# Hybrid gated recurrence and convolution layer over prompt and sample tokens

A Trainium2 kernel in Tile, and a series of changes to it. Each change is traced through the code, then its result is given.

The kernel lays its input and branch matmuls out as a list of `Unit`s. Each unit runs 24 float32r matmuls (weights and activations split into high and low parts) into one of three `ps_mm` banks and is then evacuated. While these run, `at_time` hangs the steps of the recurrence (`Hgrn`), the convolution (`Conv`) and the layer norm (`LnGroup`) on later units, so that VectorE, ScalarE and GpSimd work beside TensorE. Heads exchange data through DRAM tiles such as `g_dr` and `cv_dr`, and a last phase in pool `p3` does the output projection, the gate and the final norm. Tile supplies the waits from the accesses of each tile, so what the code must get right is the order in which it issues steps that share a buffer.

## The inputs

The reference program's inputs, by name, type and shape:

~~~text
x_prompt: float32 [1, 2048, 1024]
x_sample: float32 [8, 8, 1024]
state_hgrn: float32 [1, 8, 8, 128, 128]
state_conv: float32 [1, 8, 30, 1024]
p_prompt: float32 [1, 1, 2048, 256]
p_sample: float32 [1, 8, 8, 256]
lb_param: float32 [1, 1024]
norm_mix: float32 [1, 1024]
w_in: float32 [1, 1024, 9216]
b_in: float32 [1, 9216]
gnorm_a: float32 [1, 1024]
w_br_a: float32 [1, 1024, 1024]
conv_w: float32 [1, 31, 1024]
conv_b: float32 [1, 1024]
ln_g: float32 [1, 1024]
ln_b: float32 [1, 1024]
w_br_b: float32 [1, 1024, 1024]
w_o: float32 [1, 1024, 1024]
w_ple: float32 [1, 256, 1024]
w_ple_gate: float32 [1, 1024, 1024]
norm_ple: float32 [1, 1024]
norm_final: float32 [1024]
~~~

## The kernel

This version passes the check below. Parts that the changes do not touch are left out, as marked.

~~~python
import bisect
from contextlib import ExitStack
import concourse.bass as bass
import concourse.tile as tile
from concourse import mybir
from concourse._compat import with_exitstack
from concourse.masks import make_identity
F32 = mybir.dt.float32
F32R = mybir.dt.float32r
I32 = mybir.dt.int32
AF = mybir.ActivationFunctionType
ALU = mybir.AluOpType
PSUM = bass.MemoryType.PSUM
DRAM = bass.MemoryType.DRAM
P = 128
KB = 8
D = 1024
NH = 8
SEQ = 2048
NS = 64
T = SEQ + NS
HALF = 1024
G = 512
CW = 31
EPS = 1e-6
UNIT_OF = {"q": 0, "f": 1, "v": 2, "za": 3, "ga": 4, "gb": 5, "zb": 6, "ma": 7, "mb": 8}
def view(t, off, dims):
    return bass.AP(t.tensor, t.offset + off, [list(t.ap[0])] + [list(d) for d in dims])
def f32(ap):
    return ap.bitcast(F32)
@with_exitstack
def tile_hybrid_step(
# ... lines 33 to 38 left out
):
    nc = tc.nc
    ctx.enter_context(tc.manual_schedule())
    x_s2 = x_sample.rearrange("b t d -> (b t) d")
    p_s2 = p_sample[0].rearrange("b t d -> (b t) d")
    y_s2 = y_s.rearrange("b t d -> (b t) d")
    dram = ctx.enter_context(tc.tile_pool(name="dram", bufs=1, space=DRAM))
    g_dr = dram.tile([D, T], F32, name="g_dr")
    cv_dr = dram.tile([D, T], F32, name="cv_dr")
    zb_dr = dram.tile([D, T], F32, name="zb_dr")
    ma_dr = dram.tile([D, T], F32, name="ma_dr")
    mb_dr = dram.tile([D, T], F32, name="mb_dr")
    am_dr = dram.tile([D, T], F32, name="am_dr")
    mgh_dr = dram.tile([D, T], F32, name="mgh_dr")
    mgl_dr = dram.tile([D, T], F32, name="mgl_dr")
    const = ctx.enter_context(tc.tile_pool(name="const", bufs=1))
    xres = ctx.enter_context(tc.tile_pool(name="xres", bufs=1))
    st12 = ExitStack()
    wp = st12.enter_context(tc.tile_pool(name="wp", bufs=3))
    stg = st12.enter_context(tc.tile_pool(name="stg", bufs=6))
    ps_mm = st12.enter_context(tc.tile_pool(name="ps_mm", bufs=3, space=PSUM))
    st1 = ExitStack()
    c1 = st1.enter_context(tc.tile_pool(name="c1", bufs=1))
    h2 = st1.enter_context(tc.tile_pool(name="h2", bufs=2))
    h1 = st1.enter_context(tc.tile_pool(name="h1", bufs=1))
    xp = st1.enter_context(tc.tile_pool(name="xp", bufs=3))
    sm = st1.enter_context(tc.tile_pool(name="sm", bufs=4))
    ps_1 = st1.enter_context(tc.tile_pool(name="ps_1", bufs=1, space=PSUM))
    ident = const.tile([P, P], F32, name="ident")
    make_identity(nc, ident)
    vrow = xp.tile([P, P], F32, tag="xt", name="vrow", bufs=4)
    nc.sync.dma_start(out=vrow[0:72], in_=b_in[0].rearrange("(r c) -> r c", c=P))
    for i, vec in enumerate((norm_mix, gnorm_a, conv_b, ln_g, ln_b, norm_ple, lb_param)):
        nc.sync.dma_start(out=vrow[72 + 8 * i:80 + 8 * i], in_=vec[0].rearrange("(r c) -> r c", c=P))
    vcol = const.tile([P, P], F32, name="vcol")
    tr = ps_1.tile([P, G], F32, tag="tr", name="tr")
    nc.tensor.transpose(tr[:, 0:P], vrow, ident)
    nc.vector.tensor_copy(vcol, tr[:, 0:P])
    def bias(kind, j):
        c = UNIT_OF[kind] * 8 + j
        return vcol[:, c:c + 1]
    def vc(i, j):
        c = 72 + 8 * i + j
        return vcol[:, c:c + 1]
    NMIX, GNA, CB, LNG, LNB, NPLE, LBP = range(7)
    mhalf = const.tile([P, 1], F32, name="mhalf")
    nc.vector.memset(mhalf, -0.5)
    epst = const.tile([P, 1], F32, name="epst")
    nc.vector.memset(epst, EPS)
    onest = const.tile([P, P], F32, name="onest")
    nc.vector.memset(onest, 1.0 / D)
    lbv = c1.tile([P, NH], F32, name="lbv")
    oml = c1.tile([P, NH], F32, name="oml")
    lbt = vcol[:, 72 + 8 * LBP:80 + 8 * LBP]
    lmx = c1.tile([P, NH], F32, name="lmx")
# ... lines 94 to 101 left out
    cw_r = xp.tile([CW, D], F32, tag="xt", name="cw_r", bufs=4)
    nc.sync.dma_start(out=cw_r, in_=conv_w[0])
    cw = c1.tile([P, KB, 32], F32, name="cw")
    tr = ps_1.tile([P, G], F32, tag="tr", name="tr")
# ... lines 106 to 108 left out
    dmask = c1.tile([P, 32], F32, name="dmask")
# ... lines 110 to 112 left out
    for h in (1, 2, 4, 8, 16):
        nb = 16 // h
        red = c1.tile([P, 16], F32, name="red", tag="red", bufs=2)
# ... lines 116 to 118 left out
        m = c1.tile([P, 16], I32, name=f"lmask{h}")
# ... lines 120 to 122 left out
    smask = c1.tile([NS, 8], F32, name="smask")
    nc.vector.tensor_reduce(
        out=smask, in_=ident[0:NS, 0:NS].rearrange("p (b i) -> p b i", i=8), axis=mybir.AxisListType.X, op=ALU.add)
    lvl = [c1.tile([P, 2, 576], F32, name=f"lvl{i}") for i in range(2)]
    for t in lvl:
        nc.gpsimd.memset(t, 0.0)
    at = c1.tile([P, 4, P], F32, name="at")
    at_s = c1.tile([NS, NS], F32, name="at_s")
    qm = c1.tile([P, 8, NS], F32, name="qm")
    for t in (at, at_s, qm):
        nc.gpsimd.memset(t, 0.0)
    s_all = c1.tile([P, NH, P], F32, name="s_all")
    tails = c1.tile([P, NH, 30], F32, name="tails")
    nc.gpsimd.memset(tails, 0.0)
    d32p = ps_1.tile([P, 5, 96], F32, name="d32p")
    nc.vector.memset(d32p, 0.0)
    units = []
    clock = [0.0]
    class Unit:
        def __init__(self, n, block, xs, c0, evac, extra=0.0):
            self.n, self.block, self.xs, self.c0, self.evac = n, block, xs, c0, evac
            self.pre, self.post = [], []
            self.i = len(units)
            units.append(self)
            clock.append(clock[-1] + n / 512.0 + extra)
    blocks = []
    class Block:
        def __init__(self, src):
            self.src = src
            self.i = len(blocks)
            self.raw = self.hi = self.lo = None
            blocks.append(self)
    def load_raw(b):
        b.raw = wp.tile([P, KB, P], F32, tag="raw", name="raw", bufs=2)
        nc.sync.dma_start(out=b.raw, in_=b.src.rearrange("(k p) c -> p k c", p=P))
    def split_w(b):
        b.hi = wp.tile([P, KB, P], F32R, tag="whi", name="whi")
        b.lo = wp.tile([P, KB, P], F32R, tag="wlo", name="wlo")
        nc.scalar.activation(out=b.hi, in_=b.raw, func=AF.Copy)
        nc.vector.tensor_tensor(out=b.lo, in0=b.raw, in1=f32(b.hi), op=ALU.subtract)
        b.raw = None
    X = {}
    def x_alloc(slot):
        cap = (512, 576)[slot]
        X[slot] = (xres.tile([P, KB, cap], F32R, tag=f"x{slot}h", name=f"x{slot}h"),
                   xres.tile([P, KB, cap], F32R, tag=f"x{slot}l", name=f"x{slot}l"))
    xt = {}
    def x_load(b):
        n = P if b < 16 else NS
        t = xp.tile([P, D], F32, tag="xt", name="xt", bufs=4)
        xt[b] = t
        src = x_prompt[0, b * P:(b + 1) * P, :] if b < 16 else x_s2
        nc.sync.dma_start(out=t[0:n], in_=src)
    def x_norm(b):
        n = P if b < 16 else NS
        t = xt[b]
        ss = sm.tile([P, 2], F32, tag="xss", name="xss")
        for e in range(2):
            junk = h1.tile([P, G], F32, tag="kt", name="junk")
            nc.scalar.activation(out=junk[0:n], in_=t[0:n, e * G:(e + 1) * G], func=AF.Square, accum_out=ss[0:n, e:e + 1])
        rs = sm.tile([P, 1], F32, tag="xrs", name="xrs")
        nc.gpsimd.tensor_tensor(out=rs[0:n], in0=ss[0:n, 0:1], in1=ss[0:n, 1:2], op=ALU.add)
# ... lines 185 to 187 left out
    def x_transpose(slot, bs, pool_tags):
        xh, xl = X[slot]
        bs4 = [b for b in bs if b < 16]
        for k in range(KB):
            pool, tag = pool_tags[k % len(pool_tags)]
            pt = pool.tile([P, G], F32, tag=tag, name="xtr")
# ... lines 194 to 200 left out
    def x_transpose_sample(slot, pool_tags):
        xh, xl = X[slot]
        pool, tag = pool_tags[0]
        pt = pool.tile([P, G], F32, tag=tag, name="xtr")
# ... lines 205 to 211 left out
    todo = []
    def at_time(t, fn, where="post"):
        todo.append((t, len(todo), where, fn))
    s_state = {}
    class Hgrn:
        def __init__(self, j, tok0, smp):
            self.j, self.tok0, self.smp = j, tok0, smp
            self.n = 576 if smp else 512
            self.m = 5 if smp else 4
            self.kq = self.rp = self.v = self.za = None
        def alloc_kq(self):
            if self.kq is None:
                self.kq = h2.tile([P, 2, 576], F32, tag="kq", name="kq")
                self.rp = h2.tile([P, 2, 576], F32, tag="rp", name="rp")
                nc.gpsimd.memset(self.rp[:, 0, 0:self.n], 1.0)
        def evac_f(self, ps, o, n):
            self.alloc_kq()
            nc.scalar.activation(out=self.rp[:, 1, o:o + n], in_=ps[:, 0:n], func=AF.Sigmoid, bias=bias("f", self.j))
        def evac_q(self, ps, o, n):
            nc.scalar.activation(out=self.kq[:, 1, o:o + n], in_=ps[:, 0:n], func=AF.Silu, bias=bias("q", self.j))
        def evac_v(self, ps, o, n):
            if o == 0:
                self.vt = h1.tile([P, 576], F32, tag="vt", name="vt")
            nc.scalar.activation(out=self.vt[:, o:o + n], in_=ps[:, 0:n], func=AF.Identity, bias=bias("v", self.j))
        def evac_za(self, ps, o, n):
            if o == 0:
                self.za = h2.tile([P, 576], F32, tag="za", name="za")
            nc.scalar.activation(out=self.za[:, o:o + n], in_=ps[:, 0:n], func=AF.Silu, bias=bias("za", self.j))
        def v_turn(self):
            self.v = h2.tile([P, 4, P], F32, tag="v", name="v")
            pt = ps_1.tile([P, G], F32, tag="tr", name="vtr")
            for c in range(4):
                nc.tensor.transpose(pt[:, P * c:P * (c + 1)], self.vt[:, P * c:P * (c + 1)], ident)
            nc.scalar.activation(out=self.v, in_=pt.rearrange("p (c d) -> p c d", c=4), func=AF.Copy)
        def v_turn_sample(self):
            self.vs = h1.tile([NS, P], F32, tag="vs", name="vs")
            pt = ps_1.tile([P, G], F32, tag="tr", name="vtr")
            nc.tensor.transpose(pt[0:NS, 0:P], self.vt[:, 512:576], ident)
            nc.scalar.activation(out=self.vs, in_=pt[0:NS, 0:P], func=AF.Copy)
            self.s0 = xp.tile([P, 8, P], F32, tag="xt", name="s0", bufs=4)
            nc.sync.dma_start(out=self.s0, in_=state_hgrn[0, :, self.j].rearrange("b k v -> k b v"))
            self.vm = xp.tile([NS, 8, P], F32, tag="xt", name="vm", bufs=4)
            nc.gpsimd.tensor_tensor(
                out=self.vm, in0=self.vs.unsqueeze(1).broadcast_to([NS, 8, P]),
                in1=smask.unsqueeze(2).broadcast_to([NS, 8, P]), op=ALU.mult)
        def prep(self):
            n, j = self.n, self.j
            f = self.rp[:, 1, 0:n]
            nc.vector.tensor_scalar(
                out=f, in0=f, scalar1=oml[:, j:j + 1], scalar2=lbv[:, j:j + 1], op0=ALU.mult, op1=ALU.add)
            nc.scalar.activation(out=self.kq[:, 0, 0:n], in_=f, func=AF.Identity, scale=-1.0, bias=1.0)
            nc.vector.tensor_scalar(out=f, in0=f, scalar1=1e-30, scalar2=None, op0=ALU.max)
        def grow(self, h):
            n = self.n if h <= 4 else 512
            nb = n // (2 * h)
            io = view(self.rp, 0, [[576 + h, 2], [2 * h, nb], [1, h]])
            tt = view(self.rp, 576 + 2 * h - 1, [[-h, 2], [2 * h, nb], [0, h]])
            nc.vector.tensor_tensor(out=io, in0=io, in1=tt, op=ALU.mult)
        def decay(self, h):
            n = self.n if h <= 4 else 512
            nb = n // (2 * h)
            lv = lvl[h.bit_length() % 2]
            if h == 1:
                o, a, b = (view(t, 577, [[2, n // 2]]) for t in (lv, self.kq, self.rp))
            else:
                o, a, b = (view(t, 0, [[576 + h, 2], [2 * h, nb], [1, h]]) for t in (lv, self.kq, self.rp))
            nc.vector.tensor_tensor(out=o, in0=a, in1=b, op=ALU.mult)
        def chunks(self, h):
            for c in range(4):
                yield c, 4
            if self.smp and h <= 4:
                yield 4, 2
        def mm_diag(self):
            for c, nq in self.chunks(0):
                for b in range(nq):
                    o = P * c + 32 * b
                    nc.tensor.matmul(
                        d32p[32 * b:32 * b + 32, c, 0:32], lhsT=self.kq[:, 0, o:o + 32], rhs=self.kq[:, 1, o:o + 32],
                        start=True, stop=True)
        def mm_level(self, h):
            lv = lvl[h.bit_length() % 2]
            kk = self.kq if h == 1 else lv
            if h == 16:
                self.ab = ps_1.tile([P, 4, P], F32, tag="ab", name="ab")
            if h <= 16:
                dst, s = (self.ab, 0) if h == 16 else (d32p, 16 + 16 * h.bit_length())
                for c, nq in self.chunks(h):
                    for b in range(nq):
                        o = P * c + 32 * b
                        nc.tensor.matmul(
                            dst[32 * b:32 * b + 32, c, s:s + 16], lhsT=kk[:, 0, o:o + 32],
                            rhs=lv[:, 1, o:o + 32].rearrange("p (a e i) -> p a e i", e=2, i=h)[:, :, 1, :],
                            start=True, stop=True)
            else:
                for c in range(4):
                    for b in range(64 // h):
                        o = 2 * h * b
                        nc.tensor.matmul(
                            self.ab[o:o + h, c, o + h:o + 2 * h], lhsT=lv[:, 0, P * c + o:P * c + o + h],
                            rhs=lv[:, 1, P * c + o + h:P * c + o + 2 * h], start=True, stop=True)
        def evac_diag(self):
            m = self.m
            self.d32 = h1.tile([P, 5, 32], F32, tag="d32", name="d32")
            nc.vector.tensor_tensor(
                out=self.d32[:, 0:m], in0=d32p[:, 0:m, 0:32], in1=dmask.unsqueeze(1).broadcast_to([P, m, 32]),
                op=ALU.mult)
        def evac_level(self, h):
            m = 4 if h > 4 else self.m
            nb = 16 // h
            src = (view(self.ab, 0, [[P, 4], [16, 1], [1, 16]]) if h == 16 else
                   view(d32p, 16 + 16 * h.bit_length(), [[96, m], [h, nb], [1, h]]))
            nc.vector.copy_predicated(
                view(self.d32, h, [[32, m], [2 * h, nb], [1, h]]),
                view(lmask[h], 0, [[0, m], [h, nb], [1, h]]),
                src)
        def gather(self):
            for b in range(4):
                r = slice(32 * b, 32 * b + 32)
# ... lines 330 to 335 left out
            if self.smp:
                for b in range(2):
                    r = slice(32 * b, 32 * b + 32)
                    nc.scalar.activation(out=at_s[r, r], in_=self.d32[r, 4, :], func=AF.Copy)
        def final(self):
            n = self.n
            nc.vector.tensor_tensor(
                out=self.kq[:, :, 0:n], in0=self.kq[:, :, 0:n], in1=self.rp[:, :, 0:n], op=ALU.mult)
            if self.smp:
                nc.vector.tensor_copy(
                    view(qm, 0, [[72, 8], [1, 8]]), self.kq[:, 1, 512:576].rearrange("p (b i) -> p b i", i=8))
        def k_turn(self):
            self.kt = h1.tile([P, 4, P], F32, tag="kt", name="kt")
            pt = ps_1.tile([P, G], F32, tag="tr", name="ktr")
            for c in range(4):
                nc.tensor.transpose(pt[:, P * c:P * (c + 1)], self.kq[:, 0, P * c:P * (c + 1)], ident)
            nc.scalar.activation(out=self.kt, in_=pt.rearrange("p (c d) -> p c d", c=4), func=AF.Copy)
        def k_turn_sample(self):
            self.kts = h1.tile([NS, P], F32, tag="kts", name="kts")
            pt = ps_1.tile([P, G], F32, tag="tr", name="ktr")
            nc.tensor.transpose(pt[0:NS, 0:P], self.kq[:, 0, 512:576], ident)
            nc.scalar.activation(out=self.kts, in_=pt[0:NS, 0:P], func=AF.Copy)
        def mm_kv(self):
            self.kv = ps_1.tile([P, 4, P], F32, tag="kv", name="kv")
            for c in range(4):
                nc.tensor.matmul(self.kv[:, c, :], lhsT=self.kt[:, c, :], rhs=self.v[:, c, :], start=True, stop=True)
        def chain(self):
            j = self.j
            prev = s_state.get(j)
            st = h2.tile([P, 4, P], F32, tag="st", name="st")
# ... lines 366 to 381 left out
        def mm_o(self):
            self.o = ps_1.tile([P, 4, P], F32, tag="o", name="o")
            for c in range(4):
                last = self.s[c] is None
                nc.tensor.matmul(self.o[:, c, :], lhsT=at[:, c, :], rhs=self.v[:, c, :], start=True, stop=last)
                if not last:
                    nc.tensor.matmul(
                        self.o[:, c, :], lhsT=self.kq[:, 1, P * c:P * (c + 1)], rhs=self.s[c], start=False, stop=True)
        def norm(self, o, n, m):
            ss = sm.tile([P, 4], F32, tag="oss", name="oss")
            on = h1.tile([P, 4, P], F32, tag="on", name="on")
            for c in range(m):
                nc.scalar.activation(out=on[0:n, c, :], in_=o[0:n, c, :], func=AF.Square, accum_out=ss[0:n, c:c + 1])
            rs = sm.tile([P, 4], F32, tag="ors", name="ors")
# ... lines 396 to 399 left out
            for c in range(m):
                nc.scalar.activation(out=on[0:n, c, :], in_=o[0:n, c, :], func=AF.Copy, scale=rs[0:n, c:c + 1])
            return on
        def norm_o(self):
            self.on = self.norm(self.o, P, 4)
        def turn_o(self):
            j, t0 = self.j, self.tok0
            pt = ps_1.tile([P, G], F32, tag="tr", name="otr")
            for c in range(4):
                nc.tensor.transpose(pt[:, P * c:P * (c + 1)], self.on[:, c, :], ident)
            g = stg.tile([P, 576], F32, tag="st", name="gst")
# ... lines 411 to 413 left out
        def sample_o(self):
            self.os = ps_1.tile([P, 4, P], F32, tag="o", name="os")
            o = self.os[0:NS, 0, :]
            nc.tensor.matmul(o, lhsT=at_s, rhs=self.vs, start=True, stop=False)
            for b in range(8):
                nc.tensor.matmul(o, lhsT=qm[:, b, :], rhs=self.s0[:, b, :], start=False, stop=(b == 7))
        def sample_state(self):
            j = self.j
            dl = self.rp[:, 1, 512:576].rearrange("p (b i) -> p b i", i=8)[:, :, 7:8]
            for e in range(2):
                kv = ps_1.tile([P, 4, P], F32, tag="kv", name="kvs")
# ... lines 425 to 431 left out
            nc.sync.dma_start(out=nh_s[0, :, j].rearrange("b k v -> k b v"), in_=self.s0)
        def sample_norm(self):
            self.ons = self.norm(self.os, NS, 1)
        def sample_turn(self):
            j = self.j
            pt = ps_1.tile([P, G], F32, tag="tr", name="otr")
            nc.tensor.transpose(pt[:, 0:NS], self.ons[0:NS, 0, :], ident[0:NS, 0:NS])
            g = stg.tile([P, 576], F32, tag="st", name="gst")
            nc.vector.scalar_tensor_tensor(
                out=g[:, 0:NS], in0=pt[:, 0:NS], scalar=vc(GNA, j), in1=self.za[:, 512:576], op0=ALU.mult, op1=ALU.mult)
            nc.sync.dma_start(out=g_dr[P * j:P * (j + 1), SEQ:T], in_=g[:, 0:NS])
        def plan(self, t0, tv):
            def lv(*hs):
                out = []
                for h in hs:
                    out += [lambda h=h: self.decay(h), lambda h=h: self.mm_level(h), lambda h=h: self.grow(h)]
                return out
            def ev(*hs):
                return [lambda h=h: self.evac_level(h) for h in hs]
            smp = self.smp
            steps = [
                [self.prep, self.mm_diag] + lv(1, 2),
                lv(4, 8) + [self.evac_diag] + ev(1, 2),
                lv(16, 32) + ev(4, 8),
                lv(64) + [self.final, self.k_turn] + ([self.k_turn_sample] if smp else []) + ev(16) + [self.gather],
                [self.mm_kv, self.chain] + ([self.sample_o, self.sample_norm] if smp else []),
                ([self.sample_turn] if smp else []) + [self.mm_o, self.norm_o],
                [self.turn_o] + ([self.sample_state] if smp else []),
            ]
            for i, step in enumerate(steps):
                for fn in step:
                    at_time(t0 + 1.5 * i, fn)
            at_time(tv, self.v_turn)
            if self.smp:
                at_time(tv + 1.0, self.v_turn_sample)
    u_prev = {}
    class Conv:
        def __init__(self, j, tok0, smp):
            self.j, self.tok0, self.smp = j, tok0, smp
            self.u = None
        def evac_gb(self, ps, n):
            self.sg = h1.tile([P, G], F32, tag="sg", name="sg")
            nc.scalar.activation(out=self.sg[:, 0:n], in_=ps[:, 0:n], func=AF.Sigmoid, bias=bias("gb", self.j))
        def evac_ga(self, ps, o, n):
            j = self.j
            if self.u is None:
                self.u = h2.tile([P, 30 + G], F32, tag="u", name="u")
                prev = u_prev.get(j)
                prev = tails[:, j, :] if prev is None else prev
                nc.scalar.activation(out=self.u[:, 0:30], in_=prev, func=AF.Copy)
                if self.smp:
                    self.us = h1.tile([P, 8, 38], F32, tag="us", name="us")
# ... lines 484 to 496 left out
        def taps(self, i0, i1):
            j = self.j
            if i0 == 0:
                self.acc = h2.tile([P, G], F32, tag="acc", name="acc")
            for i in range(i0, i1):
                w = cw[:, j, i:i + 1]
                if i == 0:
                    nc.vector.tensor_scalar(
                        out=self.acc, in0=self.u[:, 0:G], scalar1=w, scalar2=vc(CB, j), op0=ALU.mult, op1=ALU.add)
                else:
                    nc.vector.scalar_tensor_tensor(
                        out=self.acc, in0=self.u[:, i:i + G], scalar=w, in1=self.acc, op0=ALU.mult, op1=ALU.add)
            if i1 == CW:
                nc.sync.dma_start(out=cv_dr[P * j:P * (j + 1), self.tok0:self.tok0 + G], in_=self.acc)
        def state_in(self):
            j = self.j
            for e in range(2):
                r = sm.tile([120, P], F32, tag="scr", name="scr", bufs=2)
                nc.sync.dma_start(
                    out=r, in_=state_conv[0, 4 * e:4 * e + 4, :, P * j:P * (j + 1)].rearrange("b r c -> (b r) c"))
                pt = ps_1.tile([P, G], F32, tag="tr", name="sctr")
# ... lines 518 to 520 left out
        def state_out(self):
            j = self.j
            for e in range(2):
                c = sm.tile([P, 120], F32, tag="sco", name="sco", bufs=2)
                nc.scalar.activation(
                    out=c.rearrange("p (b r) -> p b r", r=30), in_=self.us[:, 4 * e:4 * e + 4, 8:38], func=AF.Copy)
                pt = ps_1.tile([P, G], F32, tag="tr", name="sctr")
                nc.tensor.transpose(pt[0:120, 0:P], c, ident)
                r = sm.tile([120, P], F32, tag="scr", name="scr", bufs=2)
# ... lines 530 to 532 left out
            pt = ps_1.tile([P, G], F32, tag="tr", name="sctr")
            nc.tensor.transpose(pt[0:30, 0:P], self.u[:, G:G + 30], ident)
            r = sm.tile([120, P], F32, tag="scr", name="scr", bufs=2)
            nc.scalar.activation(out=r[0:30], in_=pt[0:30, 0:P], func=AF.Copy)
            nc.sync.dma_start(out=nc_p[0, 0, :, P * j:P * (j + 1)], in_=r[0:30])
        def sample_taps(self, i0, i1):
            j = self.j
            if i0 == 0:
                self.accs = h1.tile([P, 8, 8], F32, tag="accs", name="accs")
# ... lines 542 to 549 left out
            if i1 == CW:
                nc.sync.dma_start(
                    out=cv_dr[P * j:P * (j + 1), SEQ:T], in_=self.accs.rearrange("p b i -> p (b i)"))
        def plan(self, t0):
            n = 9
            cuts = [CW * i // n for i in range(n + 1)]
            for i in range(n):
                at_time(t0 + i * 0.98, lambda a=cuts[i], b=cuts[i + 1]: self.taps(a, b))
            if self.smp:
                at_time(t0, self.state_in)
                at_time(t0 + 2, self.state_out)
                for i in range(4):
                    at_time(t0 + 3 + i, lambda a=8 * i, b=min(8 * i + 8, CW): self.sample_taps(a, b))
    def spill(dr, j, func, kind, ps, t0, n):
        s = stg.tile([P, 576], F32, tag="st", name="sp")
        nc.scalar.activation(out=s[:, 0:n], in_=ps[:, 0:n], func=func, bias=bias(kind, j))
        nc.sync.dma_start(out=dr[P * j:P * (j + 1), t0:t0 + n], in_=s[:, 0:n])
# ... lines 567 to 570 left out
    def plan_head(hf, j):
        parts = halves[hf]
        bl = {}
        for kind in ("f", "q", "v", "za", "zb", "gb", "ga", "ma", "mb"):
            c0 = UNIT_OF[kind] * D + P * j
            bl[kind] = Block(w_in[0][:, c0:c0 + P])
        hg = [Hgrn(j, hf * HALF + G * s, hf == 1 and s == 1) for s in range(2)]
        cv = [Conv(j, hf * HALF + G * s, hf == 1 and s == 1) for s in range(2)]
        def add(kind, part):
            s, t0, c0, n = part
            evac = {
                "f": lambda ps: hg[s].evac_f(ps, c0, n),
                "q": lambda ps: hg[s].evac_q(ps, c0, n),
                "v": lambda ps: hg[s].evac_v(ps, c0, n),
                "za": lambda ps: hg[s].evac_za(ps, c0, n),
                "zb": lambda ps: spill(zb_dr, j, AF.Silu, "zb", ps, t0, n),
                "ma": lambda ps: spill(ma_dr, j, AF.Sigmoid, "ma", ps, t0, n),
                "mb": lambda ps: spill(mb_dr, j, AF.Sigmoid, "mb", ps, t0, n),
                "gb": lambda ps: cv[s].evac_gb(ps, n),
                "ga": lambda ps: cv[s].evac_ga(ps, c0, n),
            }[kind]
            Unit(n, bl[kind], s, c0, evac)
        if j == 0:
            seq = [("f", parts[0]), ("q", parts[0])] + [("f", p) for p in parts[1:]] + [("q", p) for p in parts[1:]]
        else:
            seq = [("f", p) for p in parts] + [("q", p) for p in parts]
        t_q, t_v, t_u = {}, {}, {}
        for kind, part in seq:
            add(kind, part)
            if kind == "q":
                t_q[part[0]] = clock[-1]
        for part in parts:
            add("v", part)
            t_v[part[0]] = clock[-1]
        for kind in ("za", "zb"):
            for part in parts:
# ... lines 607 to 611 left out
        for kind in ("ma", "mb"):
            for part in parts:
                add(kind, part)
        hg[0].plan(t_q[0] + 0.1, t_v[0] + 0.1)
        hg[1].plan(max(t_q[0] + 6.2, t_q[1] + 0.1), t_v[1] + 0.1)
        cv[0].plan(t_u[0] + 0.1)
        cv[1].plan(max(t_u[0] + 9.1, t_u[1] + 0.1))
    for hf in range(2):
        for j in range(NH):
            plan_head(hf, j)
    def x_from_dram(slot, t0, n):
        xh, xl = X[slot]
        for k in range(KB):
            r = stg.tile([P, 576], F32, tag="st", name="gl")
            nc.sync.dma_start(out=r[:, 0:n], in_=g_dr[P * k:P * (k + 1), t0:t0 + n])
            nc.scalar.activation(out=xh[:, k, 0:n], in_=r[:, 0:n], func=AF.Copy)
            nc.vector.tensor_tensor(out=xl[:, k, 0:n], in0=r[:, 0:n], in1=f32(xh[:, k, 0:n]), op=ALU.subtract)
    def evac_a(dm, t0, n):
        rows = slice(P * dm, P * (dm + 1))
        box = {}
        def pre():
            box["m"] = stg.tile([P, 576], F32, tag="st", name="mal")
            nc.sync.dma_start(out=box["m"][:, 0:n], in_=ma_dr[rows, t0:t0 + n])
        def evac(ps):
            s = stg.tile([P, 576], F32, tag="st", name="ams")
            nc.vector.tensor_tensor(out=s[:, 0:n], in0=ps[:, 0:n], in1=box["m"][:, 0:n], op=ALU.mult)
            nc.sync.dma_start(out=am_dr[rows, t0:t0 + n], in_=s[:, 0:n])
        return pre, evac
    def evac_b(dm, t0, n):
        rows = slice(P * dm, P * (dm + 1))
        box = {}
        def pre():
            box["m"] = stg.tile([P, 576], F32, tag="st", name="mbl")
            nc.sync.dma_start(out=box["m"][:, 0:n], in_=mb_dr[rows, t0:t0 + n])
            box["a"] = stg.tile([P, 576], F32, tag="st", name="aml")
            nc.sync.dma_start(out=box["a"][:, 0:n], in_=am_dr[rows, t0:t0 + n])
        def evac(ps):
            m, a = box["m"][:, 0:n], box["a"][:, 0:n]
            nc.vector.tensor_tensor(out=m, in0=ps[:, 0:n], in1=m, op=ALU.mult)
            nc.gpsimd.tensor_tensor(out=a, in0=m, in1=a, op=ALU.add)
            hi = p2["sb"].tile([P, G], F32R, tag="mh", name="mh", bufs=2)
            lo = p2["sb"].tile([P, G], F32R, tag="ml", name="ml", bufs=2)
            nc.scalar.activation(out=hi[:, 0:n], in_=a, func=AF.Copy)
            nc.vector.tensor_tensor(out=lo[:, 0:n], in0=a, in1=f32(hi[:, 0:n]), op=ALU.subtract)
            nc.sync.dma_start(out=mgh_dr[rows, t0:t0 + n], in_=f32(hi[:, 0:n]))
            nc.sync.dma_start(out=mgl_dr[rows, t0:t0 + n], in_=f32(lo[:, 0:n]))
        return pre, evac
    t_a = [None, None]
    t_b = [None, None]
    first = {}
    for which, w, times, ev in (("a", w_br_a, t_a, evac_a), ("b", w_br_b, t_b, evac_b)):
        for hf in range(2):
            parts = halves[hf]
            times[hf] = clock[-1]
            first[which, hf] = len(units)
            for dm in range(KB):
                b = Block(w[0][:, P * dm:P * (dm + 1)])
                for s, t0, c0, n in parts:
                    pre, e = ev(dm, t0, n)
                    u = Unit(n, b, s, c0, e)
                    u.loads = pre
    t_end = clock[-1]
    p2 = {}
    def open_p2():
        st1.close()
        st2 = ExitStack()
        p2["st"] = st2
        p2["sb"] = st2.enter_context(tc.tile_pool(name="p2", bufs=1, reuse_waits="tile"))
        p2["ps"] = st2.enter_context(tc.tile_pool(name="p2ps", bufs=1, space=PSUM, reuse_waits="tile"))
    class LnGroup:
        def __init__(self, slot, t0, n):
            self.slot, self.t0, self.n = slot, t0, n
        def load(self):
            n, t0 = self.n, self.t0
            self.cv = p2["sb"].tile([P, KB, 320], F32, tag="cv", name="cv", bufs=4)
            nc.sync.dma_start(out=self.cv[:, :, 0:n], in_=cv_dr[:, t0:t0 + n].rearrange("(k p) t -> p k t", p=P))
        def total(self, src):
            n = self.n
            s = p2["sb"].tile([P, 320], F32, tag="sum", name="sum", bufs=2)
            nc.gpsimd.tensor_tensor(out=s[:, 0:n], in0=src(0), in1=src(1), op=ALU.add)
            for k in range(2, KB):
                nc.gpsimd.tensor_tensor(out=s[:, 0:n], in0=s[:, 0:n], in1=src(k), op=ALU.add)
            return s
        def mean(self):
            n = self.n
            self.sum = self.total(lambda k: self.cv[:, k, 0:n])
        def mean_mm(self):
            n = self.n
            self.mu = p2["ps"].tile([P, 320], F32, tag="mu", name="mu")
            nc.tensor.matmul(self.mu[:, 0:n], lhsT=onest, rhs=self.sum[:, 0:n], start=True, stop=True)
        def center(self):
            n = self.n
            self.sq = p2["sb"].tile([P, KB, 320], F32, tag="sq", name="sq")
            for k in range(KB):
                nc.vector.tensor_tensor(out=self.cv[:, k, 0:n], in0=self.cv[:, k, 0:n], in1=self.mu[:, 0:n], op=ALU.subtract)
                nc.scalar.activation(out=self.sq[:, k, 0:n], in_=self.cv[:, k, 0:n], func=AF.Square)
        def var(self):
            n = self.n
            self.sum = self.total(lambda k: self.sq[:, k, 0:n])
        def var_mm(self):
            n = self.n
            vr = p2["ps"].tile([P, 320], F32, tag="vr", name="vr")
            nc.tensor.matmul(vr[:, 0:n], lhsT=onest, rhs=self.sum[:, 0:n], start=True, stop=True)
            self.rs = p2["sb"].tile([P, 320], F32, tag="rs", name="rs", bufs=2)
            nc.scalar.activation(out=self.rs[:, 0:n], in_=vr[:, 0:n], func=AF.Sqrt, bias=epst)
            nc.vector.reciprocal(out=self.rs[:, 0:n], in_=self.rs[:, 0:n])
        def scale(self):
            n, t0 = self.n, self.t0
            for k in range(KB):
                z = p2["sb"].tile([P, 320], F32, tag="zb", name="zb", bufs=3)
# ... lines 722 to 726 left out
        def split(self):
            n = self.n
            xh, xl = X[self.slot]
            o = self.t0 - (0, 512, 1024, 1536)[min(self.t0 // 512, 3)]
            for k in range(KB):
                c = self.cv[:, k, 0:n]
                nc.scalar.activation(out=xh[:, k, o:o + n], in_=c, func=AF.Copy)
                nc.vector.tensor_tensor(out=xl[:, k, o:o + n], in0=c, in1=f32(xh[:, k, o:o + n]), op=ALU.subtract)
# ... lines 735 to 748 left out
    def h0_g1():
        for b in (4, 5, 6, 7):
            x_norm(b)
        x_transpose(1, [4, 5, 6, 7], mmt)
    units[0].pre.append(h0_g1)
    h1_first = next(u.i for u in units if u.block.i == 9 * NH)
    def h1_pre():
        for b in (8, 9, 10, 11):
            x_load(b)
        for b in (8, 9, 10, 11):
            x_norm(b)
    def h1_c():
        x_alloc(0)
        x_transpose(0, [8, 9, 10, 11], mmt)
        for b in (12, 13, 14, 15):
            x_load(b)
        for b in (12, 13, 14, 15):
            x_norm(b)
    def h1_d():
        x_alloc(1)
        x_transpose(1, [12, 13, 14, 15], mmt)
        x_load(16)
        x_norm(16)
        x_transpose_sample(1, mmt)
    units[h1_first - 4].pre.append(h1_pre)
    units[h1_first - 2].post.insert(0, h1_c)
    units[h1_first - 1].post.insert(0, h1_d)
    fa0, fa1, fb0, fb1 = (first[k] for k in (("a", 0), ("a", 1), ("b", 0), ("b", 1)))
    def swap_x(slot, fn):
        def go():
            x_alloc(slot)
            fn()
        return go
    units[fa0 - 3].post.append(swap_x(0, lambda: x_from_dram(0, 0, 512)))
    units[fa0 - 1].post.append(swap_x(1, lambda: x_from_dram(1, 512, 512)))
    units[fa1 - 2].post.append(swap_x(0, lambda: x_from_dram(0, 1024, 512)))
    units[fa1 - 1].post.append(swap_x(1, lambda: x_from_dram(1, 1536, 576)))
    lns = [LnGroup(s, t0, n) for s, t0, n in (
        (0, 0, 256), (0, 256, 256), (1, 512, 256), (1, 768, 256),
        (0, 1024, 256), (0, 1280, 256), (1, 1536, 256), (1, 1792, 320))]
    units[fa1].pre.insert(0, open_p2)
    def ln_plan(g, t0):
        seq = [g.load, g.mean, g.mean_mm, g.center, g.var, g.var_mm, g.scale]
        for i, fn in enumerate(seq):
            at_time(t0 + i, fn)
    for i in range(4):
        ln_plan(lns[i], t_a[1] + 0.3 + 2.2 * i)
        ln_plan(lns[4 + i], t_b[0] + 0.3 + 2.2 * i)
    def fill(slot, a, b):
        def go():
            x_alloc(slot)
            a.split()
            b.split()
        return go
    units[fb0 - 3].post.append(fill(0, lns[0], lns[1]))
    units[fb0 - 1].post.append(fill(1, lns[2], lns[3]))
    units[fb1 - 2].post.append(fill(0, lns[4], lns[5]))
    units[fb1 - 1].post.append(fill(1, lns[6], lns[7]))
    for t, _, where, fn in sorted(todo, key=lambda e: (e[0], e[1])):
        i = min(bisect.bisect_right(clock, t + 1e-6) - 1, len(units) - 1)
        getattr(units[i], where).append(fn)
    seen = set()
    for i, u in enumerate(units):
        if u.block.i not in seen:
            seen.add(u.block.i)
            if u.block.i + 1 < len(blocks):
                split_w(blocks[u.block.i + 1])
            if u.block.i + 3 < len(blocks):
                load_raw(blocks[u.block.i + 3])
        for fn in u.pre:
            fn()
        if getattr(u, "loads", None):
            u.loads()
        ps = ps_mm.tile([P, G], F32, tag="mm", name="mm")
        xh, xl = X[u.xs]
        sl = slice(u.c0, u.c0 + u.n)
        for k in range(KB):
            for w, x in ((u.block.hi, xh), (u.block.hi, xl), (u.block.lo, xh)):
                nc.tensor.matmul(
                    ps[:, 0:u.n], lhsT=w[:, k, :], rhs=x[:, k, sl],
                    start=(k == 0 and w is u.block.hi and x is xh), stop=(k == KB - 1 and w is u.block.lo))
        for fn in u.post:
            fn()
        u.evac(ps)
    p2["st"].close()
    st12.close()
    p3 = ctx.enter_context(tc.tile_pool(name="p3", bufs=2, reuse_waits="tile"))
    ps3 = ctx.enter_context(tc.tile_pool(name="ps3", bufs=8, space=PSUM, reuse_waits="tile"))
    def big_w(src, pool, tags):
        tiles = []
        for e in range(2):
            hi = pool.tile([P, KB, G], F32R, tag=tags[0].format(e), name="bwh", bufs=1)
            lo = pool.tile([P, KB, G], F32R, tag=tags[1].format(e), name="bwl", bufs=1)
            for k in range(KB):
                r = p3.tile([P, G], F32, tag="bwr", name="bwr")
                nc.sync.dma_start(out=r, in_=src[P * k:P * (k + 1), G * e:G * (e + 1)])
                nc.scalar.activation(out=hi[:, k, :], in_=r, func=AF.Copy)
                nc.vector.tensor_tensor(out=lo[:, k, :], in0=r, in1=f32(hi[:, k, :]), op=ALU.subtract)
            tiles.append((hi, lo))
        return tiles
    nfin = p3.tile([P, D], F32, name="nfin", bufs=1)
    nc.sync.dma_start(out=nfin, in_=norm_final.rearrange("(a d) -> a d", a=1).broadcast_to([P, D]))
    wo = big_w(w_o[0], p3, ("woh{}", "wol{}"))
    wg = big_w(w_ple_gate[0], xres, ("x{}h", "x{}l"))
    wph = p3.tile([P, 2, D], F32R, name="wph", bufs=1)
    wpl = p3.tile([P, 2, D], F32R, name="wpl", bufs=1)
    for k in range(2):
        for e in range(2):
            r = p3.tile([P, G], F32, tag="bwr", name="bwr")
# ... lines 858 to 861 left out
    def rstd(t, n):
        ss = p3.tile([P, 2], F32, tag="ss", name="ss", bufs=4)
        for e in range(2):
            junk = p3.tile([P, G], F32, tag="g", name="junk")
            nc.scalar.activation(out=junk[0:n], in_=t[0:n, e * G:(e + 1) * G], func=AF.Square, accum_out=ss[0:n, e:e + 1])
        rs = p3.tile([P, 1], F32, tag="rs3", name="rs3", bufs=4)
        nc.gpsimd.tensor_tensor(out=rs[0:n], in0=ss[0:n, 0:1], in1=ss[0:n, 1:2], op=ALU.add)
        nc.gpsimd.tensor_scalar(out=rs[0:n], in0=rs[0:n], scalar1=1.0 / D, scalar2=EPS, op0=ALU.mult, op1=ALU.add)
        nc.gpsimd.tensor_tensor(out=rs[0:n], in0=rs[0:n], in1=mhalf[0:n], op=ALU.pow)
        return rs
    class Out:
        def __init__(self, b):
            self.b = b
            self.n = P if b < 16 else NS
        def load(self):
            b, n = self.b, self.n
            self.mh = p3.tile([P, KB, P], F32R, tag="mgh", name="mgh")
            self.ml = p3.tile([P, KB, P], F32R, tag="mgl", name="mgl")
            for t, dr in ((self.mh, mgh_dr), (self.ml, mgl_dr)):
                nc.sync.dma_start(out=f32(t[:, :, 0:n]), in_=dr[:, b * P:b * P + n].rearrange("(k p) t -> p k t", p=P))
            self.h = p3.tile([P, D], F32, tag="h", name="h", bufs=3)
            nc.sync.dma_start(out=self.h[0:n], in_=x_prompt[0, b * P:(b + 1) * P, :] if b < 16 else x_s2)
            self.p = p3.tile([P, 256], F32, tag="p", name="p")
            nc.sync.dma_start(out=self.p[0:n], in_=p_prompt[0, 0, b * P:(b + 1) * P, :] if b < 16 else p_s2)
        def gemm(self, lh, ll, w, e, kn, sl=None):
            n = self.n
            ps = ps3.tile([P, G], F32, tag="ps", name="ps")
            s = slice(0, G) if sl is None else sl
            for k in range(kn):
                for i, (a, c) in enumerate(((lh, w[0]), (lh, w[1]), (ll, w[0]))):
                    nc.tensor.matmul(
                        ps[0:n], lhsT=a[:, k, 0:n], rhs=c[:, k, s],
                        start=(k == 0 and i == 0), stop=(k == kn - 1 and i == 2))
            return ps
        def out_proj(self):
            n = self.n
# ... lines 898 to 902 left out
            self.hs = p3.tile([P, D], F32, tag="hs", name="hs", bufs=1)
            nc.vector.tensor_scalar(out=self.hs[0:n], in0=self.h[0:n], scalar1=rs[0:n], scalar2=None, op0=ALU.mult)
        def turn(self):
            n = self.n
            self.th = p3.tile([P, KB, P], F32R, tag="th", name="th", bufs=1)
            self.tl = p3.tile([P, KB, P], F32R, tag="tl", name="tl", bufs=1)
            for e in range(2):
                pt = ps3.tile([P, 4, P], F32, tag="ps", name="pt")
                for i in range(4):
                    k = 4 * e + i
                    nc.tensor.transpose(pt[:, i, 0:n], self.hs[0:n, P * k:P * (k + 1)], ident[0:n, 0:n])
                for i in range(4):
                    k = 4 * e + i
# ... lines 916 to 919 left out
            self.ph = p3.tile([P, 2, P], F32R, tag="ph", name="ph", bufs=1)
            self.pl = p3.tile([P, 2, P], F32R, tag="pl", name="pl", bufs=1)
            pt = ps3.tile([P, 4, P], F32, tag="ps", name="pt")
# ... lines 923 to 927 left out
        def gate(self):
            n, b = self.n, self.b
            for e in range(2):
                pp = self.gemm(self.ph, self.pl, (wph, wpl), e, 2, slice(G * e, G * (e + 1)))
                pg = self.gemm(self.th, self.tl, wg[e], e, KB)
                g = p3.tile([P, G], F32, tag="g", name="g")
# ... lines 934 to 952 left out
_INS = ['x_prompt', 'x_sample', 'state_hgrn', 'state_conv', 'p_prompt', 'p_sample', 'lb_param', 'norm_mix', 'w_in',
        'b_in', 'gnorm_a', 'w_br_a', 'conv_w', 'conv_b', 'ln_g', 'ln_b', 'w_br_b', 'w_o', 'w_ple', 'w_ple_gate',
        'norm_ple', 'norm_final']
_OUTS = [((1, 2048, 1024), 'float32'), ((8, 8, 1024), 'float32'), ((1, 1, 8, 128, 128), 'float32'),
         ((1, 1, 30, 1024), 'float32'), ((1, 8, 8, 128, 128), 'float32'), ((1, 8, 30, 1024), 'float32')]
def kernel(**inputs):
# ... lines 959 to 965 left out
    for name in _INS:
        a = _np.ascontiguousarray(inputs[name])
        arrays[f"in_{name}_dram"] = a
        args.append(nc.dram_tensor(f"in_{name}_dram", a.shape, _mybir.dt.from_np(a.dtype), kind="ExternalInput").ap())
    for i, (shape, dtype) in enumerate(_OUTS):
        dt = _mybir.dt.from_np(_np.dtype(dtype))
        args.append(nc.dram_tensor(f"out_{i}_dram", shape, dt, kind="ExternalOutput").ap())
# ... lines 973 to 977 left out
~~~

## The check

Each version is built for the chip and then run in the instruction-level simulator with its race detector on. The run must end, and the outputs must be finite and agree with the reference within bounds. A version can fail by a data race (a PSUM bank conflict among them), a semaphore race, a deadlock, NaN or inf, wrong values, a read of memory that it has not written, or a refusal by the build. The simulator fills memory that was never written with NaN and refuses most reads of bytes that still belong to an earlier tile. Tile gives a tile its slot at its first write; tiles of one tag take their slots in the order in which the code first writes them, while other ready work may be reordered; a deadlock over slots is found when the kernel is built.

## Change 1, to the kernel above

~~~diff
--- before.py
+++ after.py
@@ -804,17 +804,21 @@
     units[fb0 - 1].post.append(fill(1, lns[2], lns[3]))
     units[fb1 - 2].post.append(fill(0, lns[4], lns[5]))
     units[fb1 - 1].post.append(fill(1, lns[6], lns[7]))
-    for t, _, where, fn in sorted(todo, key=lambda e: (e[0], e[1])):
+    slots = {}
+    for t, prio, n, fn in todo:
         i = min(bisect.bisect_right(clock, t + 1e-6) - 1, len(units) - 1)
-        getattr(units[i], where).append(fn)
-    seen = set()
+        slots.setdefault(i, []).append((prio, t, n, fn))
+    uses = {}
+    for u in units:
+        uses.setdefault(u.block.i, []).append(u.i)
+    for b in range(1, len(blocks)):
+        i = uses[b - 1][0]
+        if b >= 3:
+            i = max(i, uses[b - 3][-1])
+        slots.setdefault(i, []).append((1, 0.0, b, lambda b=b: split_w(blocks[b])))
+        if b + 2 < len(blocks):
+            slots[i].append((1, 0.5, b, lambda b=b: load_raw(blocks[b + 2])))
     for i, u in enumerate(units):
-        if u.block.i not in seen:
-            seen.add(u.block.i)
-            if u.block.i + 1 < len(blocks):
-                split_w(blocks[u.block.i + 1])
-            if u.block.i + 3 < len(blocks):
-                load_raw(blocks[u.block.i + 3])
         for fn in u.pre:
             fn()
         if getattr(u, "loads", None):
@@ -827,6 +831,8 @@
                 nc.tensor.matmul(
                     ps[:, 0:u.n], lhsT=w[:, k, :], rhs=x[:, k, sl],
                     start=(k == 0 and w is u.block.hi and x is xh), stop=(k == KB - 1 and w is u.block.lo))
+        for _, _, _, fn in sorted(slots.get(i, []), key=lambda e: e[:3]):
+            fn()
         for fn in u.post:
             fn()
         u.evac(ps)
~~~

The change buckets deferred steps by unit, runs each bucket after the unit's matmuls sorted by registration number, and gives `split_w` and `load_raw` computed units. Two things are to be checked: whether registration order within a unit keeps every step after the steps whose results it reads, and whether each block's `raw`, `whi` and `wlo` are written before their first use and after their slots' last readers.

`at_time` stores `(t, len(todo), where, fn)`, so `prio` is the registration number. `Hgrn.plan` registers its steps in rising `t`; only `v_turn` and `v_turn_sample` come after steps with a larger `t`. In a first-half head with j > 0 that starts at c, `t_q[0]` is c + 3 and `t_v[0]` is c + 5. `v_turn` runs at c + 5.1, its reader `mm_kv` at c + 9.1, and a unit lasts at most 1.0, so the two never share a bucket. `hg[1]` starts 6.1 later still. `Conv.plan` and `ln_plan` register producers before readers, and `decay` and `mm_level` of one level stay adjacent.

`split_w(blocks[b])` runs behind the matmuls of `uses[b - 1][0]`, ahead of block b's first unit. With three `whi` and `wlo` slots, block b follows block b - 3 there; `max(i, uses[b - 3][-1])` puts the write behind that block's last matmul. With two `raw` slots, `load_raw(blocks[b + 2])` follows block b; its key 0.5 sorts behind the 0.0 of `split_w`, the reader that frees the slot.

Verdict: it passes the check.

Result: the version passed the check.

## Change 2, to the kernel above

~~~diff
--- before.py
+++ after.py
@@ -454,9 +454,10 @@
                 lv(4, 8) + [self.evac_diag] + ev(1, 2),
                 lv(16, 32) + ev(4, 8),
                 lv(64) + [self.final, self.k_turn] + ([self.k_turn_sample] if smp else []) + ev(16) + [self.gather],
-                [self.mm_kv, self.chain] + ([self.sample_o, self.sample_norm] if smp else []),
-                ([self.sample_turn] if smp else []) + [self.mm_o, self.norm_o],
-                [self.turn_o] + ([self.sample_state] if smp else []),
+                [self.mm_kv, self.chain],
+                [self.mm_o, self.norm_o] + ([self.sample_state] if smp else []),
+                [self.turn_o] + ([self.sample_o, self.sample_norm] if smp else []),
+                [self.sample_turn] if smp else [],
             ]
             for i, step in enumerate(steps):
                 for fn in step:
~~~

The change moves `sample_state` up to the step of `mm_o`, places `sample_o` and `sample_norm` after `turn_o`, and gives `sample_turn` a step of its own. Two things are to be checked: whether `sample_turn` at its later step still finds `ons` and `za` intact and writes `g_dr` before `x_from_dram` reads it, and whether `s0` holds the initial state when `sample_o` reads it.

`sample_turn` now runs at t0 + 10.5. Tag `on` has one buffer: `norm_o` writes it at t0 + 7.5, `turn_o` reads it at t0 + 9, and `sample_norm` then takes it for `ons`. A second-half head lasts 9 × 1088/512 = 19.125. Counted from `t_q[0]`, `sample_turn` is at 16.7, while the next head allocates `za` beyond 19 and calls `norm_o` beyond 26. After the last head, `x_from_dram(1, 1536, 576)` hangs on `units[fa1 - 1].post`, the end of 16 units of branch a. This place holds.

`v_turn_sample` loads `s0` from `state_hgrn`. `sample_state` ends with `nc.sync.dma_start(out=nh_s[0, :, j].rearrange("b k v -> k b v"), in_=self.s0)`, so the tile it sends out as the new state is `s0` itself, overwritten in place. The diff issues it at t0 + 7.5. `sample_o` reads `rhs=self.s0[:, b, :]` at t0 + 9, properly ordered behind that write. The queries therefore meet the state after all eight tokens, and the sample output is wrong.

Verdict: it gives wrong values.

Result: the version gave wrong values.

~~~text
output 0 (1, 2048, 1024): relative error 2.506e-06 (under 2e-2 is asked for); farthest at (0, 1950, 22): 15.033088684082031 for 15.177107810974121
output 1 (8, 8, 1024): relative error 1.911e-01 (under 2e-2 is asked for); farthest at (1, 0, 536): -93.65062713623047 for 212.05857849121094
output 2 (1, 1, 8, 128, 128): relative error 8.996e-06 (under 2e-2 is asked for); farthest at (0, 0, 5, 93, 108): 51.700225830078125 for 51.70293045043945
output 3 (1, 1, 30, 1024): relative error 8.041e-07 (under 2e-2 is asked for); farthest at (0, 0, 18, 200): -11.427862167358398 for -11.428085327148438
output 4 (1, 8, 8, 128, 128): relative error 1.318e-06 (under 2e-2 is asked for); farthest at (0, 3, 6, 14, 121): 25.338111877441406 for 25.338706970214844
[cut]
~~~

## Change 3, to the kernel above

~~~diff
--- before.py
+++ after.py
@@ -54,8 +54,8 @@
     const = ctx.enter_context(tc.tile_pool(name="const", bufs=1))
     xres = ctx.enter_context(tc.tile_pool(name="xres", bufs=1))
     st12 = ExitStack()
-    wp = st12.enter_context(tc.tile_pool(name="wp", bufs=3))
-    stg = st12.enter_context(tc.tile_pool(name="stg", bufs=6))
+    wp = st12.enter_context(tc.tile_pool(name="wp", bufs=3, side="right"))
+    stg = st12.enter_context(tc.tile_pool(name="stg", bufs=5, side="right"))
     ps_mm = st12.enter_context(tc.tile_pool(name="ps_mm", bufs=3, space=PSUM))
     st1 = ExitStack()
     c1 = st1.enter_context(tc.tile_pool(name="c1", bufs=1))
@@ -123,7 +123,7 @@
     smask = c1.tile([NS, 8], F32, name="smask")
     nc.vector.tensor_reduce(
         out=smask, in_=ident[0:NS, 0:NS].rearrange("p (b i) -> p b i", i=8), axis=mybir.AxisListType.X, op=ALU.add)
-    lvl = [c1.tile([P, 2, 576], F32, name=f"lvl{i}") for i in range(2)]
+    lvl = [c1.tile([P, 2, 576], F32, name=f"lvl{i}") for i in range(3)]
     for t in lvl:
         nc.gpsimd.memset(t, 0.0)
     at = c1.tile([P, 4, P], F32, name="at")
~~~

The change places pools `wp` and `stg` on the right side, cuts `stg` from six buffers to five, and allocates a third `lvl` tile. Two things are to be checked: whether five `stg` slots suffice while `evac_a` and `evac_b` hold loaded tiles and `x_from_dram` takes others, and whether all pools, including the later `p2` and `p3`, fit in SBUF under the new placement.

Tag `st` serves `sp`, `gst`, `gl`, `mal`, `ams`, `mbl` and `aml`. `spill` writes and sends its tile inside one function. In branch a, `mal` is held from `pre` to `evac`; `x_from_dram` runs between them in `post`, and each of its eight `gl` tiles is done after its own copy and subtract. Tile takes slots from a free pool, so one slot is held and four turn over. In branch b, `mbl` and `aml` hold two, and `fill` takes none. Five slots leave no write waiting for a later instruction.

While `st1` is open, the printed tiles take per partition: `const` 1,600, `xres` 69,632, `wp` 32,768, `stg` 5 × 2,304 = 11,520, `c1` 24,960 with the third `lvl`, `h2` 39,680, `h1` 11,584, `xp` 16,384 and `sm` 2,496. The sum is 210,624 of about 212,800. With `p2` (68,352) in place of the `st1` pools it is 183,872. `p3` opens after `wp` and `stg` are closed, so it meets only `const` and `xres`. `lvl[h.bit_length() % 2]` still selects buffers 0 and 1.

Verdict: it passes the check.

Result: the version passed the check.

## Change 4, to the kernel above

~~~diff
--- before.py
+++ after.py
@@ -441,26 +441,32 @@
                 out=g[:, 0:NS], in0=pt[:, 0:NS], scalar=vc(GNA, j), in1=self.za[:, 512:576], op0=ALU.mult, op1=ALU.mult)
             nc.sync.dma_start(out=g_dr[P * j:P * (j + 1), SEQ:T], in_=g[:, 0:NS])
         def plan(self, t0, tv):
-            def lv(*hs):
-                out = []
-                for h in hs:
-                    out += [lambda h=h: self.decay(h), lambda h=h: self.mm_level(h), lambda h=h: self.grow(h)]
-                return out
-            def ev(*hs):
-                return [lambda h=h: self.evac_level(h) for h in hs]
-            smp = self.smp
             steps = [
-                [self.prep, self.mm_diag] + lv(1, 2),
-                lv(4, 8) + [self.evac_diag] + ev(1, 2),
-                lv(16, 32) + ev(4, 8),
-                lv(64) + [self.final, self.k_turn] + ([self.k_turn_sample] if smp else []) + ev(16) + [self.gather],
-                [self.mm_kv, self.chain] + ([self.sample_o, self.sample_norm] if smp else []),
-                ([self.sample_turn] if smp else []) + [self.mm_o, self.norm_o],
-                [self.turn_o] + ([self.sample_state] if smp else []),
+                (self.prep, lambda: self.decay(1), lambda: self.grow(1), self.mm_diag),
+                (lambda: self.mm_level(1), lambda: self.decay(2), lambda: self.grow(2)),
+                (lambda: self.mm_level(2), lambda: self.decay(4), lambda: self.grow(4)),
+                (lambda: self.mm_level(4), lambda: self.decay(8), lambda: self.grow(8)),
+                (lambda: self.mm_level(8), lambda: self.decay(16), lambda: self.grow(16), self.evac_diag),
+                (lambda: self.mm_level(16), lambda: self.decay(32), lambda: self.grow(32),
+                 lambda: self.evac_level(1), lambda: self.evac_level(2)),
+                (lambda: self.mm_level(32), lambda: self.decay(64), lambda: self.grow(64),
+                 lambda: self.evac_level(4), lambda: self.evac_level(8)),
+                (lambda: self.mm_level(64), self.final, lambda: self.evac_level(16)),
+                (self.k_turn, self.gather),
+                (self.mm_kv, self.chain),
+                (self.mm_o, self.norm_o),
             ]
-            for i, step in enumerate(steps):
-                for fn in step:
-                    at_time(t0 + 1.5 * i, fn)
+            tail = [(self.turn_o,)]
+            if self.smp:
+                steps[8] = steps[8] + (self.k_turn_sample,)
+                tail = [(self.sample_state,), (self.turn_o, self.sample_o, self.sample_norm), (self.sample_turn,)]
+            else:
+                tail = [(), (self.turn_o,)]
+            t = t0
+            for i, s in enumerate(steps + tail):
+                for fn in s:
+                    at_time(t, fn)
+                t += 1.0
             at_time(tv, self.v_turn)
             if self.smp:
                 at_time(tv + 1.0, self.v_turn_sample)
@@ -613,7 +619,7 @@
             for part in parts:
                 add(kind, part)
         hg[0].plan(t_q[0] + 0.1, t_v[0] + 0.1)
-        hg[1].plan(max(t_q[0] + 6.2, t_q[1] + 0.1), t_v[1] + 0.1)
+        hg[1].plan(max(t_q[0] + 4.2, t_q[1] + 0.1), t_v[1] + 0.1)
         cv[0].plan(t_u[0] + 0.1)
         cv[1].plan(max(t_u[0] + 9.1, t_u[1] + 0.1))
     for hf in range(2):
~~~

The change spreads the `Hgrn` plan over one-unit steps, issues each `mm_level` one step after its `decay`, reorders the sample tail, and starts `hg[1]` two units earlier. Two things are to be checked: whether each `lvl` buffer keeps what `decay` wrote until its `mm_level` reads it while `hg[0]` and `hg[1]` overlap, and whether `s0` holds the initial state when `sample_o` reads it.

`lvl[h.bit_length() % 2]` gives h = 16 (bit length 5) and h = 1 the same buffer, `lvl[1]`. `hg[0]` starts at `t_q[0] + 0.1` and `hg[1]` at `t_q[0] + 4.2`, so 4.1 apart. Counted from the start of `hg[0]`, `decay(16)` runs at 4.0 and writes columns 16 to 31 of each 32 in the second half of `lvl[1]`. At 4.1 `hg[1]` runs `decay(1)`, whose view starts at 577 with step 2 and covers every odd column of that half. At 5.0 `hg[0]` runs `mm_level(16)`, whose `rhs` is those columns 16 to 31. Half of them belong to the other group's tokens, so its scores are wrong. `decay(2)` of `hg[1]` at 5.1 does the same to `lvl[0]` between `decay(32)` at 5.0 and `mm_level(32)` at 6.0.

The tail holds a second fault. `sample_state`, which sends `self.s0` to `nh_s` as the new state and so has overwritten it, runs one step before `sample_o` reads `self.s0`. This is met later, since `smp` is true only for `hf == 1`, while the first head of the first half already overlaps.

Verdict: it gives wrong values.

Result: the version gave wrong values.

~~~text
output 0 (1, 2048, 1024): relative error 3.244e-01 (under 2e-2 is asked for); farthest at (0, 1446, 542): 338.2644348144531 for -311.71136474609375
output 1 (8, 8, 1024): relative error 1.911e-01 (under 2e-2 is asked for); farthest at (1, 0, 536): -93.65062713623047 for 212.05857849121094
output 2 (1, 1, 8, 128, 128): relative error 8.996e-06 (under 2e-2 is asked for); farthest at (0, 0, 5, 93, 108): 51.700225830078125 for 51.70293045043945
output 3 (1, 1, 30, 1024): relative error 8.041e-07 (under 2e-2 is asked for); farthest at (0, 0, 18, 200): -11.427862167358398 for -11.428085327148438
output 4 (1, 8, 8, 128, 128): relative error 1.318e-06 (under 2e-2 is asked for); farthest at (0, 3, 6, 14, 121): 25.338111877441406 for 25.338706970214844
[cut]
~~~

## Change 5, to the kernel above

~~~diff
--- before.py
+++ after.py
@@ -441,26 +441,32 @@
                 out=g[:, 0:NS], in0=pt[:, 0:NS], scalar=vc(GNA, j), in1=self.za[:, 512:576], op0=ALU.mult, op1=ALU.mult)
             nc.sync.dma_start(out=g_dr[P * j:P * (j + 1), SEQ:T], in_=g[:, 0:NS])
         def plan(self, t0, tv):
-            def lv(*hs):
-                out = []
-                for h in hs:
-                    out += [lambda h=h: self.decay(h), lambda h=h: self.mm_level(h), lambda h=h: self.grow(h)]
-                return out
-            def ev(*hs):
-                return [lambda h=h: self.evac_level(h) for h in hs]
-            smp = self.smp
             steps = [
-                [self.prep, self.mm_diag] + lv(1, 2),
-                lv(4, 8) + [self.evac_diag] + ev(1, 2),
-                lv(16, 32) + ev(4, 8),
-                lv(64) + [self.final, self.k_turn] + ([self.k_turn_sample] if smp else []) + ev(16) + [self.gather],
-                [self.mm_kv, self.chain] + ([self.sample_o, self.sample_norm] if smp else []),
-                ([self.sample_turn] if smp else []) + [self.mm_o, self.norm_o],
-                [self.turn_o] + ([self.sample_state] if smp else []),
+                (self.prep, lambda: self.decay(1), lambda: self.grow(1), self.mm_diag),
+                (lambda: self.mm_level(1), lambda: self.decay(2), lambda: self.grow(2)),
+                (lambda: self.mm_level(2), lambda: self.decay(4), lambda: self.grow(4)),
+                (lambda: self.mm_level(4), lambda: self.decay(8), lambda: self.grow(8)),
+                (lambda: self.mm_level(8), lambda: self.decay(16), lambda: self.grow(16), self.evac_diag),
+                (lambda: self.mm_level(16), lambda: self.decay(32), lambda: self.grow(32),
+                 lambda: self.evac_level(1), lambda: self.evac_level(2)),
+                (lambda: self.mm_level(32), lambda: self.decay(64), lambda: self.grow(64),
+                 lambda: self.evac_level(4), lambda: self.evac_level(8)),
+                (lambda: self.mm_level(64), self.final, lambda: self.evac_level(16)),
+                (self.k_turn, self.gather),
+                (self.mm_kv, self.chain),
+                (self.mm_o, self.norm_o),
             ]
-            for i, step in enumerate(steps):
-                for fn in step:
-                    at_time(t0 + 1.5 * i, fn)
+            tail = [(self.turn_o,)]
+            if self.smp:
+                steps[8] = steps[8] + (self.k_turn_sample,)
+                tail = [(self.sample_state,), (self.turn_o, self.sample_o, self.sample_norm), (self.sample_turn,)]
+            else:
+                tail = [(), (self.turn_o,)]
+            t = t0
+            for i, s in enumerate(steps + tail):
+                for fn in s:
+                    at_time(t, fn)
+                t += 1.0
             at_time(tv, self.v_turn)
             if self.smp:
                 at_time(tv + 1.0, self.v_turn_sample)
~~~

The change spreads the `Hgrn` plan over one-unit steps, issues each `mm_level` one step after its `decay`, and reorders the sample tail, with the start of `hg[1]` kept. Two things are to be checked: whether `sample_o` reads `s0` before `sample_state` updates it, and whether no `decay` of `hg[1]` writes a `lvl` buffer between a `decay` of `hg[0]` and the `mm_level` that reads it.

`steps` has eleven entries, so in the sample group the tail puts `sample_state` at t0 + 11, `sample_o` at t0 + 12 and `sample_turn` at t0 + 13. `v_turn_sample` filled `s0` from `state_hgrn`. `sample_state` closes by sending `self.s0` to `nh_s`, so by then the tile holds the new state. `sample_o` multiplies `qm[:, b, :]` by `self.s0[:, b, :]` one step later and reads the updated state, so the sample output is wrong.

`hg[0]` starts at `t_q[0] + 0.1` and `hg[1]` at `t_q[0] + 6.2`. Counted from the first, `decay(64)` runs at 6.0 and fills columns 64 to 127 of each 128 in the second half of `lvl[1]`. At 6.1 `decay(1)` of `hg[1]` writes the same buffer, since bit lengths 7 and 1 are both odd: its view from 577 with step 2 hits every odd column. At 7.0 `mm_level(64)` reads `lv[:, 1, P * c + o + h:P * c + o + 2 * h]`, 64 columns with 32 of them replaced. This fault is met first, in the first half, where `smp` is still false; it spoils the prompt output.

Verdict: it gives wrong values.

Result: the version gave wrong values.

~~~text
output 0 (1, 2048, 1024): relative error 1.376e-01 (under 2e-2 is asked for); farthest at (0, 1275, 103): 196.19580078125 for -180.98489379882812
output 1 (8, 8, 1024): relative error 1.911e-01 (under 2e-2 is asked for); farthest at (1, 0, 536): -93.65062713623047 for 212.05857849121094
output 2 (1, 1, 8, 128, 128): relative error 8.996e-06 (under 2e-2 is asked for); farthest at (0, 0, 5, 93, 108): 51.700225830078125 for 51.70293045043945
output 3 (1, 1, 30, 1024): relative error 8.041e-07 (under 2e-2 is asked for); farthest at (0, 0, 18, 200): -11.427862167358398 for -11.428085327148438
output 4 (1, 8, 8, 128, 128): relative error 1.318e-06 (under 2e-2 is asked for); farthest at (0, 3, 6, 14, 121): 25.338111877441406 for 25.338706970214844
[cut]
~~~
